# A change to a kernel

A Trainium2 kernel in raw Bass. Each change is traced through the code before it is run; then its result is given, and at the end why.

## The inputs

From the reference program:

~~~python
D_MODEL = 1024
BATCH = 1
SEQ = 1024
DEPTH = 1
D_MIX = D_MODEL
HY_WIDTH = D_MIX // 4
LRU_WIDTH = D_MIX // 4
MLA_HEADS = 8
MLA_V_DIM = (D_MIX - HY_WIDTH - LRU_WIDTH) // MLA_HEADS
MLA_NOPE_DIM = MLA_V_DIM
MLA_ROPE_DIM = MLA_V_DIM // 2
MLA_KV_LORA = 4 * MLA_V_DIM
MLA_Q_LORA = 12 * MLA_V_DIM
ROPE_THETA = 10000.0
Q_BLOCK = 128
HY_ORDER = 2
HY_SHORT_CONV = 3
HY_POS_EMB = 33
HY_FILTER_FFN = 64
HY_FAST_DECAY = 0.3
HY_SLOW_DECAY = 1.5
HY_DECAY_TARGET = 1e-2
LRU_BLOCKS = 4
LRU_BLOCK_WIDTH = LRU_WIDTH // LRU_BLOCKS
LRU_CONV = 4
LRU_C = 8.0
N_EXPERTS = 16
EC_CAPACITY_FACTOR = 2
EXPERT_FF = D_MODEL
EPS = 1e-5
IN_SIZES = [(HY_ORDER + 1) * HY_WIDTH, LRU_WIDTH, LRU_WIDTH, MLA_Q_LORA, MLA_KV_LORA, MLA_ROPE_DIM]
N_IN = sum(IN_SIZES)
IN_SPLITS = [int(v) for v in np.cumsum(IN_SIZES)[:-1]]
kernel_name = "hybrid_hyena_rglru_mla_ecmoe_encoder"
F32 = jnp.float32
~~~

The reference program's inputs, by name, type and shape:

~~~text
x: float32 [1, 1024, 1024]
ln_in_g: float32 [1024]
ln_in_b: float32 [1024]
w_in: float32 [1, 1024, 2336]
hy_conv_w: float32 [1, 3, 768]
hy_conv_b: float32 [1, 768]
hy_ffn_w1: float32 [1, 33, 64]
hy_ffn_b1: float32 [1, 64]
hy_sin_f1: float32 [1, 64]
hy_ffn_w2: float32 [1, 64, 64]
hy_ffn_b2: float32 [1, 64]
hy_sin_f2: float32 [1, 64]
hy_ffn_w3: float32 [1, 64, 1024]
hy_skip: float32 [1, 2, 256]
lru_conv_w: float32 [1, 4, 256]
lru_conv_b: float32 [1, 256]
lru_wa: float32 [1, 2, 4, 64, 64]
lru_ba: float32 [1, 2, 256]
lru_wx: float32 [1, 2, 4, 64, 64]
lru_bx: float32 [1, 2, 256]
lru_lambda: float32 [1, 2, 256]
mla_q_norm_g: float32 [1, 768]
mla_w_uq: float32 [1, 768, 768]
mla_kv_norm_g: float32 [1, 256]
mla_w_ukv: float32 [1, 256, 1024]
group_norm_g: float32 [1, 1024]
w_out: float32 [1, 1024, 1024]
ln_mix_g: float32 [1, 1024]
ln_mix_b: float32 [1, 1024]
router_w: float32 [1, 1024, 16]
exp_w_gate: float32 [1, 16, 1024, 1024]
exp_w_up: float32 [1, 16, 1024, 1024]
exp_w_down: float32 [1, 16, 1024, 1024]
ln_ffn_g: float32 [1, 1024]
ln_ffn_b: float32 [1, 1024]
~~~

## The kernel

This version passes the check below. Parts that the changes do not touch are left out, as marked.

~~~python
import numpy as np
import concourse.bass as bass
from concourse import mybir
from contextlib import ExitStack
F32 = mybir.dt.float32
F32R = mybir.dt.float32r
U32 = mybir.dt.uint32
ALU = mybir.AluOpType
ACT = mybir.ActivationFunctionType
AX = mybir.AxisListType
P = 128
D = 1024
T = 1024
KT = D // P
# ... lines 15 to 18 left out
NH, DV, DR = 8, 64, 32
DQ = DV + DR
QL, KVL = 12 * DV, 4 * DV
FFN, POS = 64, 33
NE, CAP = 16, 2 * T // 16
NE2 = 32 + NE
NIN = 3 * HYW + 2 * LRW + QL + KVL + DR
# ... lines 26 to 36 left out
def shape_constants():
    f32 = np.float32
    tab = np.concatenate([np.eye(P), np.ones((P, P))], axis=1)
    partner = np.arange(P) // DR * DR + (np.arange(P) + DR // 2) % DR
    rot = np.eye(P)[partner]
    both = np.tile(np.concatenate([np.eye(DR), rot[0:DR, 0:DR]], axis=1), (P // DR, 1))
# ... lines 43 to 58 left out
    rope = 10000.0 ** (-np.arange(0, DR, 2, dtype=f32) / f32(DR))
    rang = (np.arange(T, dtype=f32)[:, None] * rope.astype(f32)[None, :]).astype(np.float64).T
    out = {
# ... lines 62 to 65 left out
        "c_rot": np.concatenate([rot, both], axis=1), "c_iota": np.arange(T)[None, :],
        "c_cos": np.concatenate([np.cos(rang), np.cos(rang)] * (P // DR)),
        "c_sin": np.concatenate([-np.sin(rang), np.sin(rang)] * (P // DR)),
    }
    return {k: np.ascontiguousarray(v, dtype=f32) for k, v in out.items()}
def encoder(nc, A, out):
    ctx = ExitStack()
    with ctx:
        def sem(name):
            return ctx.enter_context(nc.semaphore(name))
        WORDS, ARENA_AT = 53200, 16512
        arena = nc.alloc_sbuf_tensor_at("arena", [P, WORDS], F32, offset=ARENA_AT)
        psum = ctx.enter_context(nc.psum_tensor("psum", [P, 8 * HALF], F32))
        def mem(at, *dims, p0=0, p1=P):
            n = int(np.prod(dims))
            assert at + n <= WORDS
            return shaped(arena[p0:p1, at:at + n], dims)
# ... lines 83 to 98 left out
        def bank(b, n=1, p0=0, p1=P):
            return psum[p0:p1, HALF * b:HALF * (b + n)]
# ... lines 101 to 105 left out
        ident, ones = mem(0, 128), mem(128, 128)
# ... lines 107 to 124 left out
        idxf_t, gate_t = mem(728, NE), mem(744, NE)
        idx_t = mem(760, NE).bitcast(U32)
# ... lines 127 to 131 left out
        xT = mem(9168, KT, T)
# ... lines 133 to 151 left out
        win_w = [mem(at, KT, 256) for at in (33744, 35792, 37840, 41936, 31696, 33744, 35792, 37840, 33744, 35792)]
# ... lines 153 to 160 left out
        wqr = mem(29648, 6, NH * DR)
# ... lines 162 to 167 left out
        rot_in = mem(784, P + 2 * DR)
        rot, key_sum, key_turn = rot_in[:, 0:P], rot_in[:, P:P + DR], rot_in[:, P + DR:]
        qrope, rtmp, rtmp_k = mem(25552, T), mem(52176, T), mem(25552, T)
        q_at = [mem(13264, NH // 2, T, p1=DQ), mem(976, NH // 2, T, p1=DQ)]
        k_at = [mem(19408, NH // 2, T, p1=DV), mem(33744, NH // 2, T, p1=DV)]
        qs = [parts(23504, T), parts(39888, T)]
        ks = [parts(37840, T), parts(41936, T)]
        yT_at = mem(5072, 4, T)
        p_at = mem(43984, 4, T)
        p_pair = [mem(28624, T), mem(27600, T)]
        o_raw = mem(30672, 2, HALF)
        wout_in = mem(48080, 2, D)
        wout = [parts(at, D) for at in (19408, 21456, 976, 33744, 3024, 35792)] + [qs[0], ks[0]]
        (hy_hi, hy_hi32), (lru_hi, lru_hi32) = rounded("hyena_high", 13264, 2, T), rounded("lru_high", 15312, 2, T)
        y_hi, y_hi32 = [hy_hi, lru_hi], [hy_hi32, lru_hi32]
        y_lo = [rounded("hyena_low", 50128, 2, T)[0], rounded("lru_low", 17360, 2, T)[0]]
        ya_hi, ya_hi32 = rounded("heads_out_high", 27600, 2, 4, P)
        ya_lo, _ = rounded("heads_out_low", 32720, 2, 4, P)
        gin, bin_ = mem(25552, D), mem(26576, D)
        gmix, bmix = mem(11216, D), mem(12240, D)
# ... lines 188 to 194 stand in the diff
        wraw = mem(28624, WC, 4 * HALF)
        wsplit = [parts(12240 + 4096 * i, 4, HALF) for i in range(WS)]
        xe, xeT, hidT = mem(976, 2, D), parts(3024, KT, CAP), parts(7120, KT, CAP)
        sil, hid, ye = mem(5072, 2, HALF), mem(6096, D), mem(9168, 2, D)
        best, idxs = mem(10192, 4, CAP, p1=NE2), mem(10704, CAP, p1=NE2).bitcast(U32)
        pick = mem(10832, 3, NE)
        fin = mem(28624, TT, D)
        gff, bff = mem(36816, D), mem(37840, D)
        picks = nc.alloc_sbuf_tensor_at("last_picks", [P, T], F32R, offset=ARENA_AT + 4 * 38864)
        iota = mem(39888, T)
        yef = parts(40912, D)
        fin_rstd = mem(696, TT)
        s_tab, s_par, s_fmat = sem("tables_ld"), sem("params_ld"), sem("filter_mats_ld")
        s_x = [sem(f"x_ld{i}") for i in range(4)]
        s_eps, s_parT, s_parc = sem("eps_set"), sem("params_turned"), sem("params_copied")
        s_fmm, s_arg, s_sin, s_f3 = sem("ffn_psum"), sem("sine_arg"), sem("sine_done"), sem("filter_psum")
        s_hw, s_hab = sem("filter_windowed"), sem("filter_folded")
        s_st, s_sd, s_xn, s_xst, s_xp, s_xT = sem("row_stats"), sem("row_root"), sem("in_normed"), sem("xhat_stored"), sem("x_turned"), sem("xT_done")
        s_dft, s_fodd, s_kf = sem("filter_sums_psum"), sem("filter_odd_copied"), sem("spectra_done")
# ... lines 214 to 220 left out
        s_zero, s_lw, s_spa, s_spv = sem("zeroed"), sem("lru_w_ld"), sem("softplus_exp"), sem("softplus_done")
        s_gmm, s_gact, s_lact, s_lv, s_hsg = sem("gates_psum"), sem("gates_read"), sem("lru_act"), sem("lru_dve"), sem("lru_gated")
        s_sqa, s_sq, s_ssq, s_rsd, s_rb = sem("squares_added"), sem("squares"), sem("squares_summed"), sem("rms_root"), sem("rms_applied")
        s_mw, s_rope, s_krm, s_kro = sem("mla_w_ld"), sem("rope_ld"), sem("kr_partner_psum"), sem("kr_roped")
        s_vmm, s_va = sem("v_psum"), sem("v_copied")
        s_hp, s_hpa, s_hpv = sem("heads_psum"), sem("heads_copied_act"), sem("heads_copied_dve")
        s_qro, s_qkh, s_qkl = sem("queries_roped"), sem("head_high"), sem("head_split")
        s_qkp = sem("head_split_pool")
        s_qk, s_nm, s_exp, s_tr = sem("scores_psum"), sem("neg_max"), sem("exp_done"), sem("max_turned")
        s_k1, s_max = sem("key_ones"), sem("rough_scores_psum")
        s_pa, s_sum, s_oi = sem("probs_added"), sem("prob_sums"), sem("sums_inverse")
        s_mr, s_pv, s_ot, s_ov = sem("max_row"), sem("pv_psum"), sem("o_copied"), sem("o_done")
        s_on = sem("o_scale")
        s_yh, s_yl = sem("mixer_high"), sem("mixer_split")
        s_oh, s_ol = sem("heads_out_high"), sem("heads_out_split")
        s_mxa, s_mxau = sem("mix_psum_first"), sem("mix_read_first")
        s_wo, s_woh, s_wol = s_x[2:4], sem("w_out_high"), sem("w_out_split")
        s_gb = sem("gains_ld")
        s_rw, s_gff = s_rope, s_mw
# ... lines 240 to 245 stand in the diff
        s_wc, s_wcu = [sem(f"expert_w_ld{c}") for c in range(WC)], sem("expert_w_used")
        s_ie, s_xe = sem("expert_idx"), [sem(f"xe_gathered{i}") for i in range(2)]
        s_xep, s_xea, s_xev = sem("xe_turned"), sem("xeT_act"), sem("xeT_dve")
        s_whi, s_wlo = sem("expert_w_high"), sem("expert_w_split")
        s_sil, s_hid = sem("silu_done"), sem("hidden_done")
        s_ht, s_hta, s_htv = sem("hid_turned"), sem("hidT_act"), sem("hidT_dve")
        s_yea, s_yev, s_sc = sem("ye_act"), sem("ye_dve"), sem("scattered")
        s_fx, s_out = s_wc[0:TT], sem("out_stored")
        s_xf = sem("final_psum")
        s_fg, s_fi, s_fn, s_fo = sem("final_gained"), sem("final_inverse"), sem("final_normed"), sem("final_done")
        s_dve, s_act, s_pool = sem("dve_chain"), sem("act_chain"), sem("pool_chain")
        def links(eng, chain):
            count = [0]
            def link(ins):
                count[0] += 1
                ins.then_inc(chain, 1)
                eng.wait_ge(chain, count[0])
            return link
        def tokens(ap):
            return ap.rearrange("(t p) d -> p t d", p=P)
        def rows(ap):
            return ap.rearrange("(k p) n -> p k n", p=P)
# ... lines 268 to 271 left out
        w_in = rows(A["w_in"][0])
        x_tok, xh_tok, x1_tok, acc_tok = tokens(A["x"][0]), tokens(xhat_dram), tokens(x1_dram), tokens(acc_dram)
        out_tok = tokens(out[0])
        LR0, CQ0, KV0, KR0 = 3 * HYW, 3 * HYW + 2 * LRW, 3 * HYW + 2 * LRW + QL, 3 * HYW + 2 * LRW + QL + KVL
        PROJ = ([(P * m, P) for m in range(10)] + [(KV0 + P * m, P) for m in range(2)] + [(KR0, DR)]
                + [(CQ0 + P * m, P) for m in range(6)])
        N_HY, I_LR, I_LG, I_KV, I_KR, I_CQ = 6, 6, 8, 10, 12, 13
        CHUNKS = [(256 * c, 256) for c in range(5)] + [(KV0, 256), (KR0, DR)] + [(CQ0 + 256 * c, 256) for c in range(3)]
# ... lines 280 to 288 left out
        def act_read(i):
            if i in (I_KV, I_KV + 1):
                return s_sq, i - I_KV + 1
            return (s_sq, i - I_CQ + 3) if i >= I_CQ else (s_pja, min(i, I_KV) + 1)
# ... lines 293 to 295 left out
        SUMS = 10
        ROWS = 3
        ROOTS = 3
# ... lines 299 to 320 left out
        def _(sp):
            sp.dma_start(mem(0, 256), A["c_tab"]).then_inc(s_tab, 16)
            for i in range(2):
                sp.dma_start(xr_in[:, i, :], x_tok[:, i, :]).then_inc(s_x[i], 16)
            for at, src in ((C_HYW, A["hy_conv_w"][0].rearrange("k (m p) -> (k m) p", p=P)),
                            (C_HYB, A["hy_conv_b"][0].rearrange("(m p) -> m p", p=P)),
                            (C_LRW, A["lru_conv_w"][0].rearrange("k (m p) -> (k m) p", p=P)),
                            (C_LRB, A["lru_conv_b"][0].rearrange("(m p) -> m p", p=P)),
                            (C_BA, A["lru_ba"][0].rearrange("k (m p) -> (k m) p", p=P)),
                            (C_BX, A["lru_bx"][0].rearrange("k (m p) -> (k m) p", p=P)),
                            (C_LAM, A["lru_lambda"][0].rearrange("k (m p) -> (k m) p", p=P)),
                            (C_QG, A["mla_q_norm_g"][0].rearrange("(m p) -> m p", p=P)),
                            (C_KVG, A["mla_kv_norm_g"][0].rearrange("(m p) -> m p", p=P)),
                            (C_GN, A["group_norm_g"][0].rearrange("(m p) -> m p", p=P)),
                            (C_LG, A["ln_in_g"].rearrange("(m p) -> m p", p=P)),
                            (C_LB, A["ln_in_b"].rearrange("(m p) -> m p", p=P))):
                sp.dma_start(prow[at:at + src.shape[0], :], src).then_inc(s_par, 16)
            for i, name in enumerate(("hy_ffn_b1", "hy_sin_f1", "hy_ffn_b2", "hy_sin_f2")):
                sp.dma_start(frow[i:i + 1, :], A[name]).then_inc(s_par, 16)
# ... lines 340 to 349 left out
            for dst, src in ((pos_t, A["c_pos"]), (w1, A["hy_ffn_w1"][0]), (w2, A["hy_ffn_w2"][0]), (w3, A["hy_ffn_w3"][0])):
                sp.dma_start(dst, src).then_inc(s_tab, 16)
            load_w(1)
            sp.dma_start(win, rows(A["c_win"])).then_inc(s_tab, 16)
# ... lines 354 to 359 left out
            sp.dma_start(fc, rows(A["c_fc"])).then_inc(s_fmat, 16)
            sp.dma_start(fs, rows(A["c_fs"])).then_inc(s_fmat, 16)
            sp.dma_start(skipb, A["hy_skip"][0].partition_broadcast(P)).then_inc(s_dmat, 16)
            sp.wait_ge(s_pj, 4)
            sp.dma_start(dc, rows(A["c_dc"])).then_inc(s_dmat, 16)
            sp.wait_ge(s_hab, 8)
            sp.wait_ge(s_pj, 6)
            sp.dma_start(ds_, rows(A["c_ds"])).then_inc(s_dmat, 16)
            sp.wait_ge(s_dft, 4)
            for part in range(2):
# ... lines 370 to 372 left out
                sp.dma_start(ic[:, g, :], rows(A["c_ic"])[:, g, :]).then_inc((s_fmat, s_dmat)[part], 16)
                sp.dma_start(is_[:, g, :], rows(A["c_is"])[:, g, :]).then_inc((s_fmat, s_dmat)[part], 16)
# ... lines 375 to 380 left out
            sp.wait_ge(s_zero, 1)
            for d in range(2):
                for g, name in enumerate(("lru_wa", "lru_wx")):
                    for c in range(2):
                        for b in range(2):
                            sp.dma_start(lruw[64 * b:64 * b + 64, 4 * d + 2 * g + c, 64 * b:64 * b + 64],
                                         A[name][0, d, 2 * c + b]).then_inc(s_lw, 16)
            sp.wait_ge(s_hyT, 2)
            sp.wait_ge(s_pj, 10)
            for dst, name, n_k, d0 in ((wq, "mla_w_uq", 6, 0), (wqr, "mla_w_uq", 6, DV), (wk, "mla_w_ukv", 2, 0), (wv, "mla_w_ukv", 2, DV)):
                w = dst.shape[2] // NH
                for k in range(n_k):
                    src = A[name][0, P * k:P * k + P, :].rearrange("p (h n) -> p h n", h=NH)[:, :, d0:d0 + w]
                    sp.dma_start(dst[:, k, :].rearrange("p (h n) -> p h n", h=NH), src).then_inc(s_mw, 16)
            sp.wait_ge(s_z, 8)
            for dst, name in ((rot_in, "c_rot"), (cos_t, "c_cos"), (sin_t, "c_sin")):
                sp.dma_start(dst, A[name]).then_inc(s_rope, 16)
            for c in range(8, len(CHUNKS)):
                sp.wait_ge(s_pj, LAST[c - 3] + 1)
                load_w(c)
            sp.wait_ge(s_qkl, 4)
            for k in range(KT):
                if k >= 2:
                    sp.wait_ge(s_wol, k - 1)
                sp.dma_start(wout_in[:, k % 2, :], A["w_out"][0, P * k:P * k + P, :]).then_inc(s_wo[k % 2], 16)
            sp.wait_ge(s_sum, 4 * NH - 4)
            for dst, src in ((gin, A["ln_in_g"]), (bin_, A["ln_in_b"])):
                sp.dma_start(dst, src.partition_broadcast(P)).then_inc(s_gb, 16)
            sp.dma_start(xres[:, 1, :], xh_tok[:, 1, :]).then_inc(s_xh[1], 16)
            sp.wait_ge(s_gb, 32)
            sp.wait_ge(s_sum, 4 * NH - 1)
            sp.dma_start(xres[:, 0, :], xh_tok[:, 0, :]).then_inc(s_xh[0], 16)
            sp.wait_ge(s_sum, 4 * NH)
# ... lines 414 to 420 stand in the diff
                else:
                    half, kind, k = c % 2, "exp_w_down", (c - 8) // 2
                w = A[kind][0]
                w = w[e] if isinstance(e, int) else w[bass.ds(e, 1)].rearrange("a k n -> (a k) n")
                src = w[HALF * k:HALF * k + HALF, HALF * half:HALF * half + HALF]
                sp.dma_start(wraw[:, c].rearrange("p (k n) -> p k n", k=4), rows(src)).then_inc(s_wc[c], 16)
            for i in range(TT):
                sp.wait_ge(s_x1, x1_count(i))
                sp.dma_start(x1_tok[:, i, :], x1t[:, i % 2, :]).then_inc(s_x1st[i % 2], 16)
                if i + 2 < TT:
                    sp.wait_ge(s_mxau, i + 1)
                    sp.dma_start(xres[:, i % 2, :], xh_tok[:, i + 2, :]).then_inc(s_xh[i % 2], 16)
            sp.wait_ge(s_mix, TT + 1)
            for c in range(7):
                load_chunk(0, c)
            sp.wait_ge(s_lg, TT)
            for i in range(2):
                sp.wait_ge(s_acst[i], 16 * TT // 2)
            for c in range(7, WC):
                load_chunk(0, c)
            with sp.Fori(1, NE) as e:
# ... lines 442 to 444 left out
            sp.wait_ge(s_wlo, WC * (NE - 1) + 7)
            for dst, name in ((iota, "c_iota"), (gff, "ln_ffn_g"), (bff, "ln_ffn_b")):
                sp.dma_start(dst, A[name][0].partition_broadcast(P)).then_inc(s_gff, 16)
            sp.wait_ge(s_sc, 16 * (NE - 1))
            sp.wait_ge(s_wlo, WC * (NE - 1) + 8)
# ... lines 450 to 456 left out
        def _(pool):
# ... lines 458 to 467 left out
            pool.memset(lruw, 0.0).then_inc(s_zero, 1)
            def add_squares(n, done):
                pool.wait_ge(s_sq, n + 1)
                pool.tensor_tensor(sqa, sqa, sq, ALU.add).then_inc(s_sqa, 1)
                pool.wait_ge(s_sqa, done)
# ... lines 473 to 495 left out
                    head_low(1, 1)
                for n in range(TT * h, TT * h + TT):
                    if n % 2 == 0 and n >= 4:
                        add_pair(n // 2)
                    if h and h + 1 < NH and n % TT in (1, 3):
                        head_low(h + 1, n % TT // 2)
                    if n in WOUT_AT:
                        k = WOUT_AT.index(n)
                        _, lo, hi = wout[k]
                        pool.wait_ge(s_woh, k + 1)
                        w = wout_in[:, k % 2, :]
                        link(pool.tensor_scalar(w, w, par[:, C_GN + k:C_GN + k + 1], None, ALU.mult))
                        pool.tensor_tensor(lo, w, hi, ALU.subtract).then_inc(s_wol, 1)
                    if n in GROUPS_AT:
                        m = GROUPS_AT.index(n)
                        g, c = divmod(m, 2)
                        pool.wait_ge(s_yh, m + 1)
                        pool.tensor_tensor(y_lo[g][:, c, :], (yT_hy, hs)[g][:, c, :], y_hi32[g][:, c, :], ALU.subtract).then_inc(s_yl, 1)
            def heads_out_low(i):
                pool.wait_ge(s_oh, i + 1)
# ... lines 516 to 534 stand in the diff
            def gather(e, n):
                copied, col = 2 * e + 2, slice(e, e + 1) if isinstance(e, int) else bass.ds(e, 1)
                pool.tensor_copy(idx_e[:, n:n + 1], idx_t[:, col]).then_inc(s_ie, 1)
                pool.tensor_copy(gate_e[:, n % 2:n % 2 + 1], gate_t[:, col]).then_inc(s_ie, 1)
                pool.wait_ge(s_ie, copied)
                if not isinstance(e, int):
                    pool.tensor_tensor(idle[:, 0:1], eps, eps, ALU.add)
                pool.indirect_dma_start(xe[:, n % 2, :], None, x1_dram,
                                        bass.IndirectOffsetOnAxis(ap=idx_e[:, n:n + 1], axis=0)).then_inc(s_xe[n % 2], 16)
            def finish(e, n, more):
                pool.wait_ge(s_yea, e + 1)
                pool.wait_ge(s_yev, e + 1)
                if more:
                    gather(e + 2, (n + 2) % 4)
                if not (isinstance(e, int) and e == 0):
                    pool.wait_ge(s_sc, 16 * e)
                if not isinstance(e, int):
                    pool.tensor_tensor(idle[:, 1:2], eps, eps, ALU.add)
                pool.indirect_dma_start(acc_dram, bass.IndirectOffsetOnAxis(ap=idx_e[:, n:n + 1], axis=0),
# ... lines 554 to 569 left out
            with pool.Fori(0, (NE - 4) // 4) as group:
                for i in range(2, 6):
                    finish(4 * group + i, i % 4, True)
            finish(NE - 2, (NE - 2) % 4, False)
# ... lines 574 to 578 left out
        def _(act):
# ... lines 580 to 604 left out
            def hy_copy(m):
                act.wait_ge(s_ut, 2 * m + 1)
                a(g_hy[:, m // 2, :, 0, P * (m % 2):P * (m % 2) + P],
                  bank(hy_bank(m)).rearrange("p (i c) -> p i c", i=4), ACT.Copy).then_inc(s_uta, 1)
# ... lines 609 to 630 left out
            for jt in range(4):
# ... lines 632 to 634 left out
                a(fodd[:, 0, :], bank(spectra_bank(jt) + 1), ACT.Copy).then_inc(s_fodd, 1)
                a(fodd[:, 1, :], bank(spectra_bank(jt) + 3), ACT.Copy).then_inc(s_fodd, 1)
            def odd_copies(o):
                for i in range(4):
# ... lines 639 to 641 left out
                    a(odd, bank(i)[:, HYW:], ACT.Copy).then_inc(s_od, 1)
# ... lines 643 to 659 left out
            for c in range(2):
                act.wait_ge(s_hyT, c + 1)
                a(yT_hy[:, c, HALF:T], bank(2 * c), ACT.Copy)
                a(yT_hy[:, c, HALF - 1::-1], bank(2 * c + 1), ACT.Copy).then_inc(s_hyc, 1)
# ... lines 664 to 681 left out
            def squares(i, n):
                act.wait_ge(s_pj, i + 1)
                if n == 2:
                    act.wait_ge(s_ssq, 1)
                if n >= 3:
                    act.wait_ge(s_sqa, n - 2)
                a(sqa if n in (0, 2) else sq, bank(proj_bank(i), 2), ACT.Square).then_inc(s_sq, 1)
            def rms_root(dst, n, k):
                act.wait_ge(s_ssq, n)
                a(dst, bank(2, 2), ACT.Sqrt, scale=1.0 / k, bias=eps).then_inc(s_rsd, 1)
            def values_copy(t):
                act.wait_ge(s_vmm, t + 1)
                a(v_at[:, t, :], bank(t % 2), ACT.Copy).then_inc(s_va, 1)
            def lru_squares(c):
                act.wait_ge(s_hsg, c + 1)
                act.wait_ge(s_ssq, 2)
                a(sq if c else sqa, hs[:, c, :], ACT.Square).then_inc(s_sq, 1)
# ... lines 699 to 707 left out
            a(kr[DV:P, :], bank(proj_bank(I_KR), 2, DV, P), ACT.Copy).then_inc(s_pja, 1)
# ... lines 709 to 723 left out
            def heads_copy(u):
                act.wait_ge(s_hp, u + 1)
                kind, i = HEADS[u]
                if kind == "rope":
                    if i:
                        act.wait_ge(s_qro, 1)
# ... lines 730 to 733 left out
                a(dst, src, ACT.Copy, scale=1.0 if kind == "key" else SCALE).then_inc(s_hpa, 1)
            def head_high(h, part):
                if h >= 2:
                    act.wait_ge(s_qk, TT * (h - 1))
                if part == 0:
                    a(qs[h % 2][0][0:DQ, :], q_at[h // 4][:, h % 4, :], ACT.Copy).then_inc(s_qkh, 1)
                else:
                    a(ks[h % 2][0][0:DV, :], k_at[h // 4][:, h % 4, :], ACT.Copy).then_inc(s_qkh, 1)
            def rotary_high(slot):
                a(ks[slot][0][DV:DQ, :], kr[DV:DQ, :], ACT.Copy).then_inc(s_qkh, 1)
# ... lines 744 to 750 left out
            def key_ones(slot):
                a(ks[slot][0][DQ:DR1, :].rearrange("p (a b) -> p a b", a=8), ones[DQ:DR1, :].unsqueeze(1).to_broadcast([TT, 8, 128]),
                  ACT.Copy).then_inc(s_k1, 1)
            def o_copy(h):
# ... lines 755 to 757 left out
                a(o_raw[:, h % 2, :], bank(6), ACT.Copy).then_inc(s_ot, 1)
            for u in range(len(HEADS)):
                heads_copy(u)
                if u == U_HEAD0:
# ... lines 762 to 764 left out
                    act.wait_ge(s_qro, 1)
# ... lines 766 to 770 left out
            act.wait_ge(s_qro, 2)
            for n in range(N_UNIT):
# ... lines 773 to 786 left out
                if n in WOUT_AT:
                    k = WOUT_AT.index(n)
                    act.wait_ge(s_wo[k % 2], 32 + 16 * (k // 2 + 1))
                    a(wout[k][0], wout_in[:, k % 2, :], ACT.Copy, scale=par[:, C_GN + k:C_GN + k + 1]).then_inc(s_woh, 1)
                if n in GROUPS_AT:
# ... lines 792 to 795 left out
                    a(y_hi[g][:, c, :], (yT_hy, hs)[g][:, c, :], ACT.Copy).then_inc(s_yh, 1)
            o_copy(NH - 1)
            def heads_out(i):
                act.wait_ge(s_ov, N_OUT + i // 2 + 1)
                if i >= 2:
                    act.wait_ge(s_mix, i - 1)
                o = yT_at[:, :, P * i:P * i + P]
                a(ya_hi[:, i % 2], o, ACT.Copy).then_inc(s_oh, 1)
                a(o_sq[:, i % 2], o, ACT.Square).then_inc(s_sq, 1)
            def heads_root(i):
                act.wait_ge(s_ssq, ROWS + i + 1)
                a(asd[:, i:i + 1], bank(7)[:, i:i + 1], ACT.Sqrt, scale=1.0 / (NH * DV), bias=eps).then_inc(s_rsd, 1)
            heads_out(0)
            heads_out(1)
            def router_exp(i):
                act.wait_ge(s_rm, i + 1)
                a(aff[:, i % 4, 32 * (i // 4):32 * (i // 4) + NE], bank(6)[:, NE * (i % 2):NE * (i % 2) + NE], ACT.Exp, bias=rmx[:, i % 2:i % 2 + 1],
                  accum_out=rsm[:, i % 2:i % 2 + 1]).then_inc(s_re, 1)
            def x1_copy(i):
                act.wait_ge(s_x1p, 2 * i + 1)
# ... lines 816 to 821 stand in the diff
            def acc_start(i):
                act.wait_ge(s_x1, x1_count(i))
                if i >= 2:
                    act.wait_ge(s_acst[i % 2], 16 * (i // 2))
                a(accb[:, i % 2, :], x1t[:, i % 2, :], ACT.Copy, scale=ALPHA).then_inc(s_acc, 1)
                act.wait_ge(s_acc, i + 1)
                act.dma_start(acc_tok[:, i, :], accb[:, i % 2, :]).then_inc(s_acst[i % 2], 16)
            for i in range(TT):
                if i:
                    x1_copy(i - 1)
                heads_root(i)
                if i >= 2:
# ... lines 834 to 839 stand in the diff
            router_exp(TT - 2)
            x1_copy(TT - 1)
            router_exp(TT - 1)
            acc_start(TT - 1)
            def high(e, c):
                act.wait_ge(s_wc[c], 16 * e + 16)
                if not (isinstance(e, int) and WC * e + c < WS):
                    act.wait_ge(s_wcu, WC * e + (c + 1 - WS))
                a(flat(wsplit[c % WS][0]), wraw[:, c], ACT.Copy).then_inc(s_whi, 1)
            def turned(dst, b, bank_, event, n, done):
                act.wait_ge(event, n)
                a(flat(dst[0])[:, HALF * b:HALF * b + HALF], bank(bank_), ACT.Copy).then_inc(done, 1)
            def expert(e, slot, first, last):
                for c in range(WC):
                    ahead = c + WS - 1
                    if (ahead < WC or not last) and not (first and slot == 0 and ahead < WS):
                        high(e + ahead // WC, ahead % WC)
                    if c in (1, 5):
                        act.wait_ge(s_wcu, WC * e + (c + 1))
# ... lines 859 to 863 left out
                    if c >= 10 and last:
                        act.wait_ge(s_wcu, WC * e + (c + 1))
                        cols = slice(HALF * (c - 10), HALF * (c - 10) + HALF)
                        a(yef[0][:, cols], bank(c - 4), ACT.Copy, scale=gate_e[:, slot:slot + 1]).then_inc(s_yea, 1)
                    elif c == 10:
# ... lines 869 to 871 left out
                        a(ye[:, slot, 0:HALF], bank(6), ACT.Copy, scale=gate_e[:, slot:slot + 1]).then_inc(s_yea, 1)
            for i in range(2):
                act.wait_ge(s_x1st[i], 16 * TT // 2)
            act.wait_ge(s_lg, TT)
# ... lines 876 to 884 left out
            with act.Fori(2, NE - 2, 2) as e:
                expert(e, 0, False, False)
                expert(e + 1, 1, False, False)
            expert(NE - 2, 0, False, False)
            expert(NE - 1, 1, False, True)
            for i in range(TT):
# ... lines 891 to 894 left out
                a(fin[:, i, :], fin[:, i, :], ACT.Copy, scale=fin_rstd[:, i:i + 1]).then_inc(s_fn, 1)
        @block.tensor
        def _(pe):
            mm = pe.matmul
            def x_turn(i):
# ... lines 900 to 904 left out
                for k in range(KT):
# ... lines 906 to 915 left out
            def project_half(i, j):
# ... lines 917 to 919 left out
                for k in range(KT):
                    if i == 0:
                        pe.wait_ge(s_xT, 8 + max(k + 1, 2) + 16 * j)
                    ins = mm(bank(proj_bank(i) + j), win_w[c][:, k, at:at + P], xT[:, k, HALF * j:HALF * j + HALF], start=(k == 0), stop=(k == KT - 1))
# ... lines 924 to 932 left out
            for j in range(2):
                mm(bank(6 + j, p1=FFN), w1, pos_t[:, HALF * j:HALF * j + HALF], start=True, stop=True).then_inc(s_fmm, 1)
            project_half(1, 1).then_inc(s_pj, 1)
            def taps_filter(nt):
# ... lines 937 to 940 left out
                for d in range(2):
                    ins = mm(bank(6 + d), h2[:, P * nt:P * nt + P], w3[:, HALF * d:HALF * d + HALF], start=True, stop=True)
                ins.then_inc(s_f3, 1)
            def spectra(jt):
                if jt >= 2:
                    pe.wait_ge(s_kf, 4 * (jt - 1))
                for b, mat, part in ((2, fs, 1), (3, fs, 1), (0, fc, 0), (1, fc, 0)):
# ... lines 948 to 952 left out
                    for n in range(4):
                        nt = 4 * (b % 2) + n
                        ins = mm(bank(spectra_bank(jt) + b), mat[:, nt, P * jt:P * jt + P], hf[:, nt, part, :], start=(n == 0), stop=(n == 3))
# ... lines 956 to 958 left out
            def project(i, k0=0, k1=KT):
# ... lines 960 to 962 left out
                p0 = DV if i == I_KR else 0
# ... lines 964 to 969 left out
                for k in range(k0, k1):
                    for j in range(2):
                        ins = mm(bank(proj_bank(i) + j, 1, p0, p0 + w), win_w[c][:, k, at:at + w], xT[:, k, HALF * j:HALF * j + HALF],
                                 start=(k == 0), stop=(k == KT - 1))
                if k1 == KT:
                    ins.then_inc(s_pj, 1)
            def project_key():
# ... lines 977 to 981 left out
                for j in range(2):
                    for k in range(KT):
                        p0 = DV + DR * (k % 2)
                        ins = mm(bank(proj_bank(I_KR) + j, 1, p0, p0 + DR), win_w[c][:, k, 0:DR], xT[:, k, HALF * j:HALF * j + HALF],
                                 start=(k < 2), stop=(k >= KT - 2))
                ins.then_inc(s_pj, 1)
            def key_partners():
# ... lines 989 to 991 left out
                pe.wait_ge(s_rsd, 1)
                for b, mat in ((0, key_turn), (2, key_sum)):
                    for j in range(2):
                        ins = mm(bank(b + j, 1, DV, DQ), mat[DV:P, :], kr[DV:P, HALF * j:HALF * j + HALF], start=True, stop=True)
# ... lines 996 to 1006 left out
            for j in range(2):
                pe.wait_ge(s_sin, j + 1)
                mm(bank(6 + j, p1=FFN), w2, h1[:, HALF * j:HALF * j + HALF], start=True, stop=True).then_inc(s_fmm, 1)
# ... lines 1010 to 1043 left out
            def conv(o):
# ... lines 1045 to 1048 left out
                for f in range(9):
                    if f < 8:
                        if f >= 2 or o:
                            pe.wait_ge(s_yf, 8 * o + f - 1 if f >= 2 else 8)
                        for part, mat in enumerate((dc, ds_)):
                            for i in range(4):
                                ins = mm(bank(4 + f % 2)[:, HYW * part:HYW * part + HYW], mat[:, i, P * f:P * f + P], pm[:, part, i, :],
                                         start=(i == 0), stop=(i == 3))
                        ins.then_inc(s_uf, 1)
                    if f:
# ... lines 1059 to 1067 left out
                        for i in range(4):
                            mm(bank(i)[:, 0:HYW], ic[:, g, P * i:P * i + P], yf[:, g % 2, 0:HYW], start=(g == 0), stop=(g == 7), skip_group_check=True)
                            ins = mm(bank(i)[:, HYW:], is_[:, g, P * i:P * i + P], yf[:, g % 2, HYW:], start=False, stop=(g == 7), skip_group_check=True)
# ... lines 1071 to 1086 left out
            def gates(q, j):
# ... lines 1088 to 1094 left out
                for g in range(2):
                    ins = mm(bank(g), lruw[:, 4 * d + 2 * g + c, :], xr[:, c, HALF * j:HALF * j + HALF], start=True, stop=True)
                ins.then_inc(s_gmm, 1)
            def sum_squares(n):
                pe.wait_ge(s_sqa, (1, 6, 7)[n])
                if n:
                    pe.wait_ge(s_rsd, n)
                for j in range(2):
                    ins = mm(bank(2 + j), ones, sqa[:, HALF * j:HALF * j + HALF], start=True, stop=True)
                ins.then_inc(s_ssq, 1)
            def values(t):
                if t >= 2:
                    pe.wait_ge(s_va, t - 1)
                for k in range(2):
                    ins = mm(bank(t % 2), ckv[:, k, P * t:P * t + P], wv[:, k, :], start=(k == 0), stop=(k == 1))
# ... lines 1110 to 1145 left out
            def rough(h, qt, b):
                q, k = qs[h % 2][0], ks[h % 2][0]
                for j in range(2):
                    ins = mm(bank(b + j), q[0:DQ, P * qt:P * qt + P], k[0:DQ, HALF * j:HALF * j + HALF], start=True, stop=True)
# ... lines 1150 to 1153 left out
            def rough_first(qt):
# ... lines 1155 to 1158 left out
                if qt == 3:
                    pe.wait_ge(s_qro, 2)
                rough(0, qt, 2 * (qt % 2))
            for u, (kind, i) in enumerate(HEADS):
# ... lines 1163 to 1171 left out
                for k in range(n_k):
                    for j in range(2):
                        ins = mm(bank(heads_bank(u) + j), w[:, k, P * i:P * i + P], src[:, k, HALF * j:HALF * j + HALF], start=(k == 0), stop=(k == n_k - 1))
# ... lines 1175 to 1181 left out
                if u and HEADS[u - 1][0] == "rope":
                    r = HEADS[u - 1][1]
                    pe.wait_ge(s_hpa, u)
                    if r:
                        pe.wait_ge(s_qro, r)
                    else:
                        pe.wait_ge(s_rsd, 3)
                    if r:
                        pe.wait_ge(s_nm, 2)
                    for j in range(2):
                        ins = mm(bank(2 + j), rot, qrope[:, HALF * j:HALF * j + HALF], start=True, stop=True)
# ... lines 1193 to 1201 left out
            def scores(n):
                h, kb = divmod(n, TT)
                if h == 0 and kb == 0:
# ... lines 1205 to 1207 left out
                    pe.wait_ge(s_qro, 2)
# ... lines 1209 to 1218 left out
                for j in range(2):
                    out_, qc = bank(2 * (n % 2) + j), slice(HALF * j, HALF * j + HALF)
                    mm(out_, k[0][0:DR1, kc], q[0][0:DR1, qc], start=True, stop=False)
                    mm(out_, k[0][0:DQ, kc], q[1][0:DQ, qc], start=False, stop=False)
                    ins = mm(out_, k[1][0:DQ, kc], q[0][0:DQ, qc], start=False, stop=True)
                ins.then_inc(s_qk, 1)
            def pv(n):
# ... lines 1226 to 1229 left out
                for j in range(2):
                    ins = mm(bank(6, 1, DV * j, DV * j + DV), v_at[:, kb, DV * h:DV * h + DV], p_at[:, n % 4, HALF * j:HALF * j + HALF],
                             start=(kb == 0), stop=(kb == TT - 1))
                ins.then_inc(s_pv, 1)
            def sum_pair(q):
# ... lines 1235 to 1238 left out
                for j in range(2):
                    ins = mm(bank(7, 1, DV * j, DV * j + DV), ones[:, 0:DV], p_pair[q % 2][:, HALF * j:HALF * j + HALF],
# ... lines 1241 to 1259 left out
                        max_turn(h + 1)
                    if m == 2:
                        sum_pair(4 * h)
                        sum_pair(4 * h + 1)
                    if m == 3:
                        sum_pair(4 * h + 2)
                    pv(n)
                    pv(n + 1)
                    for qt in slots.get((m, 2), ()):
                        rough_next(h + 1, qt)
                if more:
                    scores(TT * h + TT)
                    scores(TT * h + TT + 1)
            sum_pair(4 * NH - 1)
            def x1_turn(i):
                for b in range(2):
                    pe.wait_ge(s_x1, i + 1 if b == 0 else x1_count(i))
                    if i:
                        pe.wait_ge((s_x1ta, s_x1tv)[b], i)
# ... lines 1279 to 1294 stand in the diff
            def mix_half(b0, j, k, high, low, first, last):
                out_, cols = bank(b0 + j), slice(HALF * j, HALF * j + HALF)
                mm(out_, high, wout[k][0][:, cols], start=first, stop=False)
                mm(out_, high, wout[k][1][:, cols], start=False, stop=False)
                return mm(out_, low, wout[k][0][:, cols], start=False, stop=last)
            def mix(b0, k, high, low, first, last):
                mix_half(b0, 0, k, high, low, first, last)
                return mix_half(b0, 1, k, high, low, first, last)
            for i in range(TT):
                if i:
                    pe.wait_ge(s_mxau, i)
                for k in range(4):
                    ins = mix(0, k, y_hi[k // 2][:, k % 2, P * i:P * i + P], y_lo[k // 2][:, k % 2, P * i:P * i + P], k == 0, k == 3)
# ... lines 1308 to 1335 stand in the diff
                ins = pe.transpose(bank(7, p1=NE2)[:, P * i:P * i + P], aff[:, i, :], ident)
            ins.then_inc(s_afT, 1)
            logits(TT - 1)
            pe.wait_ge(s_aff, TT)
            pe.transpose(bank(7, p1=NE2)[:, 3 * P:4 * P], aff[:, 3, :], ident).then_inc(s_afT, 1)
            pe.wait_ge(s_topk, 1)
            for i in range(4):
                ins = pe.transpose(bank(4)[:, NE2 * i:NE2 * i + NE2], best[:, i, :], ident[0:NE2, 0:NE2])
            ins.then_inc(s_idxp, 1)
            def xe_turn(e, slot, b, bank_):
                if b == 0:
                    pe.wait_ge(s_xe[slot], 16 if isinstance(e, int) and e < 2 else 8 * e + (16 if slot == 0 else 8))
                for k in range(4):
                    ins = pe.transpose(bank(bank_)[:, P * k:P * k + P], xe[:, slot, HALF * b + P * k:HALF * b + P * k + P], ident)
                ins.then_inc(s_xep, 1)
            def hid_turn(e, b):
                if b:
                    pe.wait_ge(s_htv, 2 * e + 1)
                pe.wait_ge(s_hid, 2 * e + b + 1)
# ... lines 1355 to 1357 left out
            def expert(e, slot, last):
                zero = isinstance(e, int) and e == 0
                for c in range(WC):
# ... lines 1361 to 1375 left out
                    for k in range(k0, k0 + 4):
                        mm(bank(out_bank), src[0][:, k, :], whi[:, k % 4, :], start=(k == 0), stop=False)
                        mm(bank(out_bank), src[0][:, k, :], wlo[:, k % 4, :], start=False, stop=False)
                        ins = mm(bank(out_bank), src[1][:, k, :], whi[:, k % 4, :], start=False, stop=(k == KT - 1))
# ... lines 1380 to 1396 left out
            with pe.Fori(2, NE - 2, 2) as e:
                expert(e, 0, False)
                expert(e + 1, 1, False)
            expert(NE - 2, 0, False)
            expert(NE - 1, 1, True)
            pe.wait_ge(s_topk, 2)
            for i in range(TT):
                pe.wait_ge(s_fx[i], 16 * NE + 16)
                if i >= 4:
                    pe.wait_ge(s_fg, i - 3)
                for j in range(2):
                    if i == 3:
                        pe.wait_ge(s_yev, NE + 1)
                    mm(bank(2 * (i % 4) + j), ident, fin[:, i, HALF * j:HALF * j + HALF], start=True, stop=False)
                for j in range(2):
                    pe.wait_ge(s_yev, NE + j)
                    out_, pick_i, cols = bank(2 * (i % 4) + j), picks[:, P * i:P * i + P], slice(HALF * j, HALF * j + HALF)
                    mm(out_, pick_i, yef[0][:, cols], start=False, stop=False)
                    ins = mm(out_, pick_i, yef[1][:, cols], start=False, stop=True)
                ins.then_inc(s_xf, 1)
        @block.vector
        def _(v):
# ... lines 1419 to 1607 left out
            v.wait_ge(s_rsd, 1)
# ... lines 1609 to 1623 left out
            v.wait_ge(s_rsd, 2)
# ... lines 1625 to 1633 left out
            def rope(i):
# ... lines 1635 to 1637 left out
                for h in range(4):
                    rows_ = slice(DR * h, DR * h + DR)
                    ins = tt(q_at[i][DV:DQ, h, :], qrope[rows_, :], rtmp[rows_, :], ALU.add)
                ins.then_inc(s_qro, 1)
# ... lines 1642 to 1661 left out
            for u, (kind, i) in enumerate(HEADS):
# ... lines 1663 to 1668 left out
                if u == U_HEAD0 - 1:
                    v.wait_ge(s_rsd, 3)
# ... lines 1671 to 1717 left out
            def router_max(i):
                b = i % 2
                v.wait_ge(s_lg, i + 1)
                v.tensor_reduce(rmx[:, b:b + 1], bank(6)[:, NE * b:NE * b + NE], AX.X, ALU.max, negate=True).then_inc(s_rm, 1)
            def router_share(i):
                b = i % 2
                v.wait_ge(s_re, i + 1)
                link(v.reciprocal(rri[:, b:b + 1], rsm[:, b:b + 1]))
                e_ = aff[:, i % 4, 32 * (i // 4):32 * (i // 4) + NE]
                ts(e_, e_, rri[:, b:b + 1], None, ALU.mult).then_inc(s_aff, 1)
            def x1_copy(i):
                v.wait_ge(s_x1p, 2 * i + 2)
                if i >= 2:
                    v.wait_ge(s_lg, i - 1)
                v.tensor_copy(x1T[i % 2][:, HALF:], bank(5)).then_inc(s_x1tv, 1)
            link(v.memset(aff, 0.0))
            for i in range(TT):
# ... lines 1735 to 1747 left out
                v.wait_ge(s_rsd, ROOTS + i + 1)
# ... lines 1749 to 1801 left out
            lo_a, lo_i = b4[:, 0, 0:NE], b4[:, 1, 0:NE]
            link(v.tensor_copy(pick[:, 0:2, :], b4[:, 2:4, 32:32 + NE]))
# ... lines 1804 to 1818 left out
            def expert(e, slot, first, last):
                for c in range(WC):
# ... lines 1821 to 1832 left out
                    if c == 8 and last:
                        v.wait_ge(s_gff, 16 * 16 + 48)
                        link(v.tensor_copy(idxf_t[:, 0:1], idx_t[:, NE - 1:NE]))
                        ts(picks[:, :], iota, idxf_t[:, 0:1], None, ALU.is_equal).then_inc(s_topk, 1)
                    if c >= 10 and last:
                        v.wait_ge(s_yea, NE - 1 + c - 9)
# ... lines 1839 to 1850 left out
            with v.Fori(2, NE - 2, 2) as e:
                expert(e, 0, False, False)
                expert(e + 1, 1, False, False)
            expert(NE - 2, 0, False, False)
            expert(NE - 1, 1, False, True)
# ... lines 1856 to 1863 left out
_INS = ["x", "ln_in_g", "ln_in_b", "w_in", "hy_conv_w", "hy_conv_b", "hy_ffn_w1", "hy_ffn_b1", "hy_sin_f1",
        "hy_ffn_w2", "hy_ffn_b2", "hy_sin_f2", "hy_ffn_w3", "hy_skip", "lru_conv_w", "lru_conv_b", "lru_wa", "lru_ba",
        "lru_wx", "lru_bx", "lru_lambda", "mla_q_norm_g", "mla_w_uq", "mla_kv_norm_g", "mla_w_ukv", "group_norm_g",
        "w_out", "ln_mix_g", "ln_mix_b", "router_w", "exp_w_gate", "exp_w_up", "exp_w_down", "ln_ffn_g", "ln_ffn_b"]
# ... lines 1868 to 1882 left out
~~~

## The check

Each version is built for the chip and then run in the instruction-level simulator with its race detector on. The run must end, and the outputs must be finite and agree with the reference within bounds. A version can fail by a data race, a semaphore race, a deadlock, NaN or inf, wrong values, a read of memory that it has not written, or a refusal by the build. The simulator fills memory that was never written with NaN and refuses most reads of bytes that still belong to an earlier tile.

## Change 1, to the kernel above

~~~diff
--- before.py
+++ after.py
@@ -188,7 +188,8 @@
         o_sq = mem(39888, 2, 4, P)
         xres, x1t = mem(28624, 2, D), mem(48080, 2, D)
         x1T = [mem(43984, D), mem(45008, D)]
-        rw = mem(52176, KT, NE)
+        rw, lg_part = mem(52176, KT, DR), mem(52432, 2, P)
+        lg_sum = mem(432, DR)
         accb = mem(46032, 2, D)
         affT = mem(9168, T // 2, p1=NE2)
         WC, WS = 12, 4
@@ -240,6 +241,7 @@
         s_xh = s_x[0:2]
         s_res, s_mix, s_mixu, s_x1 = sem("residual"), sem("mix_psum"), sem("mix_read"), sem("x1_done")
         s_x1st, s_acst, s_acc = [sem(f"x1_stored{i}") for i in range(2)], [sem(f"acc_stored{i}") for i in range(2)], sem("acc_scaled")
+        s_lp, s_lc = sem("logit_parts"), sem("logit_parts_copied")
         s_x1p, s_x1ta, s_x1tv, s_lg = sem("x1_turned"), sem("x1T_act"), sem("x1T_dve"), sem("logits")
         s_rm, s_re, s_aff, s_afT = sem("router_max"), sem("router_exp"), sem("affinity"), sem("affinity_turned")
         s_topk, s_idxp, s_idxc = sem("topk_done"), sem("idx_turned"), sem("idx_ready")
@@ -414,7 +416,9 @@
             for dst, src in ((gmix, A["ln_mix_g"][0]), (bmix, A["ln_mix_b"][0])):
                 sp.dma_start(dst, src.partition_broadcast(P)).then_inc(s_gb, 16)
             sp.wait_ge(s_ov, N_OUT + 4)
-            sp.dma_start(rw, rows(A["router_w"][0])).then_inc(s_rw, 16)
+            sp.wait_ge(s_zero, 2)
+            sp.dma_start(rw[:, :, 0:NE], rows(A["router_w"][0])).then_inc(s_rw, 16)
+            sp.dma_start(lg_sum, A["c_rot"][:, P:P + DR]).then_inc(s_rw, 16)
             def load_chunk(e, c):
                 if c < 8:
                     half, kind, k = c // 4, ("exp_w_gate", "exp_w_up")[c % 4 // 2], c % 2
@@ -516,19 +520,29 @@
                 if i >= 2:
                     pool.wait_ge(s_mix, i - 1)
                 pool.tensor_tensor(ya_lo[:, i % 2], yT_at[:, :, P * i:P * i + P], ya_hi32[:, i % 2], ALU.subtract).then_inc(s_ol, 1)
+            def add_heads_squares(i):
+                pool.wait_ge(s_sq, SUMS + i + 1)
+                o = o_sq[:, i % 2]
+                link(pool.tensor_tensor(o[:, 0:2], o[:, 0:2], o[:, 2:4], ALU.add))
+                pool.tensor_tensor(o[:, 0], o[:, 0], o[:, 1], ALU.add).then_inc(s_sqa, 1)
             def residual(i):
                 res = xres[:, i % 2, :]
                 pool.wait_ge(s_xh[i % 2], 32 + 16 * (i // 2 + 1))
                 link(pool.tensor_tensor(res, res, gin, ALU.mult))
                 pool.tensor_tensor(res, res, bin_, ALU.add).then_inc(s_res, 1)
+            pool.wait_ge(s_qro, 2)
+            pool.memset(rw, 0.0).then_inc(s_zero, 1)
             pool.wait_ge(s_gb, 32)
             residual(0)
             heads_out_low(0)
+            add_heads_squares(0)
             heads_out_low(1)
             residual(1)
+            add_heads_squares(1)
             for i in range(2, TT):
                 residual(i)
                 heads_out_low(i)
+                add_heads_squares(i)
             def gather_first(e):
                 pool.indirect_dma_start(xe[:, e, :], None, x1_dram,
                                         bass.IndirectOffsetOnAxis(ap=idx_t[:, e:e + 1], axis=0)).then_inc(s_xe[e], 16)
@@ -816,6 +830,11 @@
                 if i >= 2:
                     act.wait_ge(s_lg, i - 1)
                 a(x1T[i % 2][:, 0:HALF], bank(4), ACT.Copy).then_inc(s_x1ta, 1)
+            def logit_copy(i):
+                act.wait_ge(s_lp, i + 1)
+                if i >= 2:
+                    act.wait_ge(s_lg, i - 1)
+                a(lg_part[:, i % 2, :], bank(6)[:, P + P * (i % 2):2 * P + P * (i % 2)], ACT.Copy).then_inc(s_lc, 1)
             def mix_root(i):
                 act.wait_ge(s_st, TT + i + 1)
                 a(sd[:, i % 2:i % 2 + 1], mv[:, i % 2, 1:2], ACT.Sqrt, bias=eps).then_inc(s_sd, 1)
@@ -834,6 +853,8 @@
                     router_exp(i - 2)
                 if i + 2 < TT:
                     heads_out(i + 2)
+                if i:
+                    logit_copy(i - 1)
                 mix_root(i)
                 if i + 1 < TT:
                     acc_start(i)
@@ -1279,16 +1300,30 @@
                     for k in range(4):
                         ins = pe.transpose(bank(4 + b)[:, P * k:P * k + P], x1t[:, i % 2, HALF * b + P * k:HALF * b + P * k + P], ident)
                     ins.then_inc(s_x1p, 1)
+            def logit_parts(i):
+                if i == 0:
+                    pe.wait_ge(s_rw, 48 + 32)
+                if i >= 2:
+                    pe.wait_ge(s_lc, i - 1)
+                pe.wait_ge(s_x1ta, i + 1)
+                pe.wait_ge(s_x1tv, i + 1)
+                for k in range(KT):
+                    p0 = DR * (k % 4)
+                    ins = mm(bank(6, 1, p0, p0 + DR)[:, P + P * (i % 2):2 * P + P * (i % 2)], rw[:, k, :], x1T[i % 2][:, P * k:P * k + P],
+                             start=(k < 4), stop=(k >= 4))
+                ins.then_inc(s_lp, 1)
+            def logits_of_parts(i):
+                pe.wait_ge(s_lc, i + 1)
+                if i:
+                    pe.wait_ge(s_re, i)
+                mm(bank(6)[:, NE * (i % 2):NE * (i % 2) + NE], lg_part[:, i % 2, :], lg_sum[:, 0:NE], start=True, stop=True).then_inc(s_lg, 1)
             def logits(i):
-                if i == 0:
-                    pe.wait_ge(s_rw, 48 + 16)
-                else:
-                    pe.wait_ge(s_re, i)
+                pe.wait_ge(s_re, i)
                 pe.wait_ge(s_x1ta, i + 1)
                 for k in range(KT):
                     if k == KT // 2:
                         pe.wait_ge(s_x1tv, i + 1)
-                    ins = mm(bank(6)[:, NE * (i % 2):NE * (i % 2) + NE], x1T[i % 2][:, P * k:P * k + P], rw[:, k, :], start=(k == 0), stop=(k == KT - 1))
+                    ins = mm(bank(6)[:, NE * (i % 2):NE * (i % 2) + NE], x1T[i % 2][:, P * k:P * k + P], rw[:, k, 0:NE], start=(k == 0), stop=(k == KT - 1))
                 ins.then_inc(s_lg, 1)
             pe.wait_ge(s_wol, KT)
             pe.wait_ge(s_yl, 4)
@@ -1308,28 +1343,30 @@
                 ins.then_inc(s_mxa, 1)
                 if i:
                     x1_turn(i - 1)
-                pe.wait_ge(s_sq, SUMS + i + 1)
+                pe.wait_ge(s_sqa, 7 + i + 1)
                 if i == 0:
                     pe.wait_ge(s_ov, N_OUT + 4)
                 else:
                     pe.wait_ge(s_rsd, ROOTS + i)
-                for c in range(4):
-                    ins = mm(bank(7)[:, i:i + 1], o_sq[:, i % 2, c, :], ones[:, 0:1], start=(c == 0), stop=(c == 3))
-                ins.then_inc(s_ssq, 1)
+                mm(bank(7)[:, i:i + 1], o_sq[:, i % 2, 0, :], ones[:, 0:1], start=True, stop=True).then_inc(s_ssq, 1)
                 pe.wait_ge(s_ol, i + 1)
                 if i:
                     pe.wait_ge(s_mixu, i)
                 if i + 1 < TT:
                     for c in range(4):
+                        if i and c == 2:
+                            logit_parts(i - 1)
                         ins = mix(2, 4 + c, ya_hi[:, i % 2, c, :], ya_lo[:, i % 2, c, :], c == 0, c == 3)
                     ins.then_inc(s_mix, 1)
                 else:
                     for j in range(2):
+                        if j:
+                            logit_parts(i - 1)
                         for c in range(4):
                             ins = mix_half(2, j, 4 + c, ya_hi[:, i % 2, c, :], ya_lo[:, i % 2, c, :], c == 0, c == 3)
                         ins.then_inc(s_mix, 1)
                 if i:
-                    logits(i - 1)
+                    logits_of_parts(i - 1)
             x1_turn(TT - 1)
             pe.wait_ge(s_aff, TT - 1)
             for i in range(3):
~~~

### Trace

1. Hunks in order.
- Layout: `rw` grows to 8x32 words at 52176..52431. `lg_part` is 52432..52687, `lg_sum` is 432..463.
- New semaphores `s_lp`, `s_lc`.
- SP: waits `s_zero` 2, loads `rw[:, :, 0:NE]` and `lg_sum`, both on `s_rw`.
- Pool: `add_heads_squares`, a memset of `rw`, and calls interleaved with `residual` and `heads_out_low`.
- ACT: `logit_copy(i-1)` after `heads_out(i+2)`. It reads bank 6 columns 128..383.
- PE: `logit_parts` writes bank 6 columns 128..383 by quadrant. `logits_of_parts` writes bank 6 columns 0..31. `logits` remains for the last tile.
- PE loop: one sum-of-squares matmul waits on `s_sqa`; `logit_parts(i - 1)` sits inside the second mix, `logits_of_parts(i - 1)` after it.

2. Space and first writers. Does new `rw` or `lg_part` overlap live data? `rtmp` is 52176..53199, and `y_lo[0]` ends at 50128+2048 = 52176. The last printed reads of `rtmp` are the adds in `rope`, whose last one raises `s_qro`; Pool waits `s_qro` 2 before the memset, and ACT waited on 2 before attention. Columns 16..31 of each `rw` block come from the memset, columns 0..15 from the DMA, which waits `s_zero` 2. The owners of words 432..463 are in left-out lines 107 to 124, so that placement cannot be checked.

3. Counts on `s_rw`. It is `s_rope`: three loads give 48, two new ones give 80. PE waits 48 + 32 = 80, the full total, so both loads have landed.

4. Arithmetic. `c_rot[:, P:P+DR]` is the first half of `both`, four stacked 32x32 identities. `logit_parts` puts k = 0 and 4 in partitions 0..31, up to k = 3 and 7 in 96..127. `lg_part[32g+e, token]` times `lg_sum[32g+e, e]` sums the four g, giving [token, expert]. Shapes agree: `rw[:, k, :]` is 128x32, `x1T` block 128x128, output 32x128. All 128 partitions are written before the copy.

5. Accumulation bits. k = 0..3 start, each in its own quadrant; k = 4..7 add. The Trainium skill's PSUM page says a starting matmul clears bits for its bank and the quadrants it writes. No other start falls in bank 6 between them, and the open mix group is in banks 2 and 3. The sums survive.

6. Squares. `sum_squares` uses `s_sqa` up to 7; the new wait is 8 for i=0, 11 for i=3, 15 for i=7. Pool adds halves 0:2 and 2:4, links, then adds 0 and 1, so one block holds the total. Reuse of `o_sq[i%2]`: ACT `heads_out(i)` waits `s_mix` i-1, whose matmul follows the square sum of i-2 on PE. No stale read.

7. Can the longer Pool chain block? For i=2, PE needs `s_sqa` 10. Pool needs `residual(2)`, whose `xh` load needs x1 of tile 0 and `s_mxau` 1, and `heads_out_low(2)`, which needs `s_mix` 1 and `heads_out(2)` from ACT trip 0. All come from earlier PE work. For i=7 the same holds with x1 of tile 5 and `s_mix` 6.

8. Can ACT and PE block each other? ACT trip i reaches `heads_out(i + 2)`, which waits `s_mix` i+1, before `logit_copy(i-1)`. PE reaches that increment after `logit_parts(i-1)`, which needs only `s_lc` i-2, the x1T copies and, for i=1, `s_rw` 80. `logits_of_parts(i-1)` then waits `s_lc` i. For i=1, PE finishes the mix, ACT proceeds, copies, and PE continues. The last trip has no `heads_out`. `s_lg` reaches 7 from parts and 8 from `logits(7)`. There is no cycle in the printed lines.

9. Buffers of `lg_part`. `logit_copy(i)` for i>=2 waits `s_lg` i-1, so the matmul that read the same half is complete.

10. Bank 6 as a bank. The old `logits(i)` waited `s_re` i, so the exponential of tile i-1 had finished reading bank 6 before PE wrote it, although the columns alternate. Does `logit_parts` keep that? Its waits are `s_rw` 80 for i=0, `s_lc` i-1, `s_x1ta` i+1 and `s_x1tv` i+1; there is none on `s_re` or `s_rm`.

11. Trip i=3 by hand. PE ended trip 2 with `logits_of_parts(1)`, `s_lg` = 2. In trip 3 PE does `x1_turn(2)`, the square sum (`s_ssq` = ROWS+4), mix c = 0 and 1, then `logit_parts(2)`: `s_lc` 1, `s_x1ta` 3, `s_x1tv` 3. ACT trip 3 does `x1_copy(2)` (raises `s_x1ta` to 3), `heads_root(3)` (waits for that square sum), then `router_exp(1)`, which reads `bank(6)[:, 16:32]` on all partitions. So `s_x1ta` 3 is raised before the exponential starts, and `s_lc` 1 came from ACT trip 1. The remaining PE waits, `s_mixu` 3, `s_mxau` 3, `s_x1` 3, `s_x1ta` 2, `s_x1tv` 2, `s_sqa` 11, `s_ol` 4 and `s_rsd` ROOTS+3, concern earlier trips or Pool. `s_rsd` ROOTS+3 is `heads_root(2)`, from ACT trip 2.

12. Is there a hidden path through DVE? `s_x1tv` 3 could carry the order only if `router_share(1)` preceded `x1_copy(2)` on VectorE. Lines 1735 to 1747 are left out, so this is not settled by print. The printed `x1_copy` body waits only `s_x1p` and `s_lg` i-1, and nothing in it waits on `s_re`. `logits_of_parts` does wait `s_re`, but after the parts have been written.

13. What it means. After the shared square sum, PE runs twelve mix matmuls and then writes bank 6, while ACT runs a root and the exponential reading bank 6. Only elapsed time separates them. The PSUM page says a TensorE write and a ScalarE read of one bank and quadrant collide even at disjoint columns. `router_max(1)` may be exposed too, depending on its unseen place. First exposed trip: i=2, `logit_parts(1)` against `router_exp(0)`. Trips 3 to 7 repeat it.

14. Other neighbours. `logit_copy` reads bank 6 after `s_lp`, and PE next writes the bank after `s_lc`. In ACT order the copy follows the exponential, so `logits_of_parts` is safe. `router_max(i-1)` waits `s_lg` i, hence follows the copy. For `logits(7)`, `s_re` 7 covers both. Only `logit_parts` is open.

15. Weighing. Values, counts and progress hold in the printed lines. The fault met first is the unguarded `logit_parts` write into bank 6 beside `router_exp`, from trip 2 on. It would vanish only if unseen VectorE order carries `s_re` into `s_x1tv`, or if disjoint columns are not flagged. The forecast is a bank conflict reported as a data race.

Verdict before the run: it fails with a data race (chance of passing: 35 in 100).

### Result

The version failed with a data race.

~~~text
PsumBankConflict: PSUM bank conflict (core 0): PE WRITE(psum) and the earlier DVE READ(psum) both use PSUM bank 6, partitions 0-31, and nothing orders them: the earlier instruction is DVE instruction #480 and engine PE is only synchronized with DVE instructions through #479.
Prior Instruction I-7102 : DVE TensorReduce wait:S[logits]>=1 out=[dt.float32@arena_49_set+690:[[53200, 128], [1, 1]]] in=[dt.float32@psum_set+3072:[[4096, 128], [1, 16]]] op=AluOpType.max axis=AxisListType.X negate=True  update:S[router_max]++1
Current Instruction I-4455 :  PE Matmult wait:S[x1T_dve]>=2 out=[dt.float32@psum_set+3328:[[4096, 32], [1, 128]]] in=[dt.float32@arena_49_set+45008:[[53200, 128], [1, 128]], dt.float32@arena_49_set+52176:[[53200, 128], [1, 32]]] start_tensor_calc=True stop_tensor_calc=False tile_size=(128, 32) tile_position=(0, 0) 
~~~

## Why change 1 failed

Another version passed the same check. Against the failing version:

~~~diff
--- before.py
+++ after.py
@@ -834,7 +834,7 @@
                 act.wait_ge(s_lp, i + 1)
                 if i >= 2:
                     act.wait_ge(s_lg, i - 1)
-                a(lg_part[:, i % 2, :], bank(6)[:, P + P * (i % 2):2 * P + P * (i % 2)], ACT.Copy).then_inc(s_lc, 1)
+                a(lg_part[:, i % 2, :], bank(7)[:, P + P * (i % 2):2 * P + P * (i % 2)], ACT.Copy).then_inc(s_lc, 1)
             def mix_root(i):
                 act.wait_ge(s_st, TT + i + 1)
                 a(sd[:, i % 2:i % 2 + 1], mv[:, i % 2, 1:2], ACT.Sqrt, bias=eps).then_inc(s_sd, 1)
@@ -1305,11 +1305,12 @@
                     pe.wait_ge(s_rw, 48 + 32)
                 if i >= 2:
                     pe.wait_ge(s_lc, i - 1)
+                pe.wait_ge(s_rsd, ROOTS + i + 2)
                 pe.wait_ge(s_x1ta, i + 1)
                 pe.wait_ge(s_x1tv, i + 1)
                 for k in range(KT):
                     p0 = DR * (k % 4)
-                    ins = mm(bank(6, 1, p0, p0 + DR)[:, P + P * (i % 2):2 * P + P * (i % 2)], rw[:, k, :], x1T[i % 2][:, P * k:P * k + P],
+                    ins = mm(bank(7, 1, p0, p0 + DR)[:, P + P * (i % 2):2 * P + P * (i % 2)], rw[:, k, :], x1T[i % 2][:, P * k:P * k + P],
                              start=(k < 4), stop=(k >= 4))
                 ins.then_inc(s_lp, 1)
             def logits_of_parts(i):
@@ -1344,6 +1345,8 @@
                 if i:
                     x1_turn(i - 1)
                 pe.wait_ge(s_sqa, 7 + i + 1)
+                if i >= 2:
+                    pe.wait_ge(s_lc, i - 1)
                 if i == 0:
                     pe.wait_ge(s_ov, N_OUT + 4)
                 else:
~~~

The PE instruction waits on `x1T_dve` >= 2 and writes at psum+3328. Bank 6 starts at 3072, so this is column 256 = P + P*1: the first matmul (k = 0) of `logit_parts(1)`, issued in PE trip i = 2. The DVE instruction is `router_max(0)`, which waits on `logits` >= 1 and reads columns 0..15 of the same bank.

In PE trip 1, `logits_of_parts(0)` raises `s_lg` to 1, which frees `router_max(0)`. In trip 2 `logit_parts(1)` waits only on `s_x1ta` 2 and `s_x1tv` 2, with no `s_lc` wait for i < 2. The message says PE is synchronized with DVE through #479 and the reduce is #480. #479 is likely `x1_copy(1)`.

The passing kernel had `logits(i)` wait `s_re` i. `router_exp` waits on `s_rm`, so that covered both readers.

The repair moves the parts and `logit_copy` to `bank(7)`. That bank is also read by `heads_root`, so `pe.wait_ge(s_rsd, ROOTS + i + 2)` makes `logit_parts(i)` follow `heads_root(i + 1)`. This is a cure: the two streams no longer share a bank.

The deciding rule is in the message and in the Trainium skill's PSUM page: a TensorE write and a VectorE read of one bank and quadrant collide even at disjoint columns. A chip would be harmed whenever the two overlap in time (not run).

The trace in hindsight. The forecast was right. Step 10 decided it: it noticed that `logit_parts` has no wait on `s_re` or `s_rm`, where the old `logits(i)` had one. Step 13 named the correct first trip, i = 2, and `logit_parts(1)`. It put `router_exp(0)` first and said `router_max(1)` "may be exposed too". The reported reader is `router_max(0)`. `router_exp(0)` waits for it through `s_rm`, so the same missing order leaves both open.

Step 12 left open whether unseen VectorE order closed the gap. The message settles that: DVE order known to PE ends at #479, one short of the reduce. Step 2 rested on left-out lines for words 432..463, and no message reports that placement.

To carry over. When a new matmul output goes into spare columns of a PSUM bank in use, check that PE waits for every ScalarE and VectorE reader of that bank and quadrant, since disjoint columns do not separate them. When it moves to another bank, repeat the check against that bank's readers.
